# A change to a kernel

A Trainium2 kernel in raw Bass. Each change is traced through the code before it is run; then its result is given, and at the end why.

## The inputs

From the reference program:

~~~python
D_MODEL = 1024
BATCH = 1
SEQ = 128
DEPTH = 1
DEC_BATCH = 1
DEC_SEQ = 512
PAST_LEN = 128
GRID_W = 64
EPS = 1e-6
POOL_WIDTH = 256
POOL_GROUPS = 4
POOL_WINDOWS = (2, 4, 8, 16)
HYENA_WIDTH = 256
HYENA_BANDS = 16
HYENA_EMB = 1 + 2 * HYENA_BANDS
HYENA_FFN = 64
SCONV_WIDTH = 256
NA_HEADS = 8
NA_HEAD_DIM = 64
NA_WIDTH = NA_HEADS * NA_HEAD_DIM
NA_ROWS = 8
NA_COLS = 16
QBLK_COLS = 16
KBLK_COLS = 32
CTX_QBLK = 128
N_BRANCH = 4
IN_WIDTH = POOL_WIDTH + 3 * HYENA_WIDTH + 3 * SCONV_WIDTH + 3 * NA_WIDTH
MOE_GROUPS = 4
MOE_EXPERTS_PER_GROUP = 8
MOE_TOP_K = 2
MOE_D_FF = 256
kernel_name = 'hybrid_dit_step'
~~~

The reference program's inputs, by name, type and shape:

~~~text
x_prompt: float32 [1, 128, 1024]
x_sample: float32 [1, 512, 1024]
cache_k: float32 [1, 1, 128, 8, 64]
cache_v: float32 [1, 1, 128, 8, 64]
c: float32 [1, 1024]
c_ctx: float32 [1024]
w_ada: float32 [1, 1024, 6144]
b_ada: float32 [1, 6144]
norm_mix: float32 [1, 1024]
w_in: float32 [1, 1024, 3328]
w_gate: float32 [1, 1024, 4096]
b_gate: float32 [1, 4096]
pool_w: float32 [1, 4, 64, 64]
pool_scale: float32 [1, 256]
hyena_conv: float32 [1, 3, 768]
hyena_f1: float32 [1, 33, 64]
hyena_fb1: float32 [1, 64]
hyena_f2: float32 [1, 64, 64]
hyena_fb2: float32 [1, 64]
hyena_f3: float32 [1, 64, 256]
hyena_freq: float32 [1, 64]
hyena_decay: float32 [1, 256]
hyena_bias: float32 [1, 256]
sconv_w: float32 [1, 3, 256]
na_rpb: float32 [1, 8, 15, 31]
w_br_a: float32 [1, 256, 1024]
w_br_b: float32 [1, 256, 1024]
w_br_c: float32 [1, 256, 1024]
w_br_d: float32 [1, 512, 1024]
w_out: float32 [1, 1024, 1024]
norm_ffn: float32 [1, 1024]
w_route_group: float32 [1, 1024, 4]
b_route_group: float32 [1, 4]
w_route_exp: float32 [1, 4, 1024, 8]
b_route_exp: float32 [1, 4, 8]
w_e_gate: float32 [1, 4, 8, 1024, 256]
w_e_up: float32 [1, 4, 8, 1024, 256]
w_e_down: float32 [1, 4, 8, 256, 1024]
norm_final: float32 [1024]
~~~

## The kernel

This version passes the check below. Parts that the changes do not touch are left out, as marked.

~~~python
from contextlib import ExitStack
import numpy as np
import concourse.bass as bass
from concourse import mybir
F32 = mybir.dt.float32
U32 = mybir.dt.uint32
I32 = mybir.dt.int32
ALU = mybir.AluOpType
ACT = mybir.ActivationFunctionType
AX = mybir.AxisListType
P = 128
D = 1024
KD = D // P
TC, TL = 128, 512
T = TC + TL
NT = T // P
GRID_W = 64
HEADS, HD = 8, 64
NG, NE, FF = 4, 8, 256
EXPERTS = NG * NE
EPS = 1e-6
SCALE = HD ** -0.5
NEG = -1e30
PAD = 8
CPAD = PAD
LPAD = PAD + TC + PAD
WPAD = LPAD + TL + PAD
NBL, NBC = 3 * TL // 4, 3 * TC // 4
RPB_R, RPB_C = 15, 31
BROWS = 14
RPB_PAD = 64
CAP = 100
BLOCKS = -(-T // CAP)
LIST = BLOCKS * CAP
NPAIR = 2 * T
NOV = 16
W0 = 384
CW_ = 256
CHUNKS = [256, 512, 768, 1024, 1280, 1536, 0, 1792, 2048, 2304, 2560, 2816, 3072]
V_CHUNKS = (11, 12)
CHUNK_OF = {at // P + i: c for c, at in enumerate(CHUNKS) if c < 11 for i in range(2)}
SLOT = {t: n % 8 for n, t in enumerate([2, 3, 4, 5, 6, 7, 8, 9, 10, 11, 12, 13, 0, 1])}
BRANCHES = [(0, 0, 2), (2, 2, 2), (1, 1, 2), (3, 3, 4)]
def layout(items):
    at, out = 0, {}
    for name, n in items:
        out[name] = (at, at + n)
        at += n
    out["_"] = (0, at)
    return out
CB = layout([("ident", P), ("ones", P), ("before", P), ("window", GRID_W), ("negdist", NT), ("gid", NG),
             ("eid", NE), ("slot0", EXPERTS), ("pair", 2 * NT), ("invwin", 2), ("edge", 2 * 4 * PAD),
             ("eps", 1), ("thr", BLOCKS - 1), ("blk", 2 * (BLOCKS - 1)), ("iota", NOV), ("nopair", 1)])
CV = layout([("b_ada", 48), ("norm_mix", 8), ("b_gate", 32), ("norm_ffn", 8), ("pool_scale", 2),
             ("hyena_bias", 2), ("hyena_conv", 18), ("sconv_w", 6)])
CW = layout([("c", 16), ("fb1", 1), ("fb2", 1), ("freq", 1)])
def constants():
    f = np.float32
    blob = np.zeros((P, CB["_"][1]), f)
    def put(name, v):
        blob[:v.shape[0], CB[name][0]:CB[name][1]] = v
# ... lines 62 to 70 left out
    put("gid", np.tile(np.arange(NG) - 64.0, (P, 1)))
    put("eid", np.tile(np.arange(NE) - 64.0, (P, 1)))
    put("slot0", np.tile(np.arange(EXPERTS) * float(LIST), (P, 1)))
# ... lines 74 to 85 left out
    put("thr", np.tile(CAP * (np.arange(BLOCKS - 1) + 1.0), (P, 1)))
    e, b = i[:32, None], np.arange(BLOCKS - 1)[None, :] + 1
    put("blk", np.stack([e + 0 * b, e * LIST + b * CAP], 2).reshape(32, -1))
    put("iota", np.tile(np.arange(NOV), (P, 1)))
    put("nopair", np.full((P, 1), 2.0 * NPAIR))
    def odd_dft(L):
        n = 3 * L // 2
        a = 2 * np.pi * ((2 * np.arange(n // 2)[None, :] + 1) * np.arange(n)[:, None] % (2 * n)) / (2 * n)
        fwd = np.concatenate([np.cos(a[:L]), -np.sin(a[:L])], 1)
        b = a[L // 2:L // 2 + L].T * 1.0
        inv = np.concatenate([np.cos(b), -np.sin(b)], 0) * (2.0 / n)
        return fwd.astype(f), inv.astype(f)
# ... lines 98 to 104 left out
    def embed(L):
        t = np.arange(L, dtype=f)
        w = f(2.0 * np.pi / L) * t
        bands = np.linspace(1e-4, 15, 16, dtype=f)
        a = (w[:, None] * bands).astype(f)
        return np.concatenate([(t / f(L - 1))[:, None], np.cos(a), -np.sin(a)], 1).T
    z = np.concatenate([embed(TC), embed(TL)], 1).astype(f)
    lists = np.full((EXPERTS, LIST), 2.0 * NPAIR, f)
    return {"blob": blob, "dft": dft, "z": z, "lists": lists}
def make_steps():
    s = [("vec", 1), ("ada", 0), ("f1",), ("ada", 1), ("f2",), ("vec", 0), ("adaT", 0), ("ada", 2), ("f3", 0), ("f3", 1),
         ("adaT", 1), ("ada", 3), ("nrm",), ("adaT", 2), ("adaT", 3)]
    s += [("xT", t) for t in range(NT)]
    s += [("p", t) for t in (2, 3, 4, 5, 6, 7, 8, 9, 10, 11)] + [("uT", 0), ("uT", 1)]
    s += [("p", t) for t in (12, 13, 0, 1)] + [("dft", k) for k in range(4)]
    s += [("p", t) for t in range(14, 22)] + [("pw", 0), ("pw", 1), ("idft", 0), ("idft", 1)]
    s += [("v", t) for t in range(NT)] + [("krow",), ("ckT",)]
    n = 0
    for b in range(len(BRANCHES)):
        for dj in range(KD):
            att = n < 4 * NT
            if att:
                s += [("S", 2 * n), ("S", 2 * n + 1)]
            if 0 < n <= 4 * NT:
                s += [("OT", n - 1)]
            s += [("gate", b, dj)]
            if att:
                s += [("PT", 2 * n), ("PT", 2 * n + 1)]
            s += [("br", b, dj)]
            if att:
                s += [("O", n)]
            if n % 3 == 2 and n < 18:
                s += [("ada", 4 + n // 3)]
            if n % 3 == 0 and 0 < n <= 18:
                s += [("adaT", 3 + n // 3)]
            n += 1
        if b == 2:
            s += [("rows",)]
    for t in range(NT):
        s += [("out", t)]
        if t >= 1:
            s += [("hT", t - 1)]
        if t >= 2:
            s += [("route", t - 2)]
    s += [("hT", NT - 1), ("route", NT - 2), ("route", NT - 1)]
    s += [("ada", 10), ("pos",), ("count",), ("further",), ("lists",), ("ada", 11), ("turn",), ("adaT", 10),
          ("adaT", 11), ("rows2",)]
    return s
STEPS = make_steps()
AT = {s: n for n, s in enumerate(STEPS)}
assert len(AT) == len(STEPS)
def loads_of(step):
    k = step[0]
    if k == "ada":
        return [("ada", step[1], h) for h in range(2)]
    if k == "p":
        return [("win", CHUNK_OF[step[1]])]
    if k == "v":
        return [("win", c) for c in V_CHUNKS]
    if k == "gate":
        return [("gate", step[1], step[2] // 2)]
    if k == "br":
        return [("branch", step[1], i) for i in range(BRANCHES[step[1]][2] // 2)]
    if k == "out":
        return [("wout", i) for i in range(KD // 2)]
    return []
RING, HELD = 4, 2
SLOTF = 2048
LAST = {}
# ... lines 174 to 176 left out
LOADS = list(LAST.items())
PLACE, _used = {}, [[] for _ in range(RING + HELD)]
# ... lines 179 to 182 left out
    PLACE[_name] = (_slot, len(_used[_slot]) + 1, _used[_slot][-1] if _used[_slot] else None)
    _used[_slot].append(_last)
def job(m):
    n = m // 2
    return 2 * (n // NT) + m % 2, n % NT
def build(nc, I, O):
    with ExitStack() as ctx:
        def sb(name, n, parts=P, dt=F32):
            return ctx.enter_context(nc.sbuf_tensor(name, [parts, n], dt))
        def sem(name):
            return ctx.enter_context(nc.semaphore(name))
# ... lines 194 to 196 left out
        ada = sb("ada", 48 * 2)
        mod = sb("mod", 8 * KD)
        scT = sb("scT", 16)
# ... lines 200 to 204 left out
        RA = sb("hT_region", KD * T)
        RR = sb("ring_region", (RING + HELD) * SLOTF)
        RY = sb("mixer_region", 6 * T)
        RQ = sb("qkv_region", 12 * T)
        RP = sb("padded_region", 8 * WPAD)
        RD = sb("dft_region", 8 * NBL + 2 * NBC + 6 * TL + 2 * TC)
        RB = sb("bias_region", 2 * BROWS * GRID_W)
        RH = sb("hyena_region", 8800)
        def c_(name, parts=P):
            return cb[0:parts, CB[name][0]:CB[name][1]]
        def v_(name):
            return colv[:, CV[name][0]:CV[name][1]]
        ident = c_("ident")
        hT = RA[:, :].rearrange("p (k t) -> p k t", k=KD)
        ring = [RR[:, SLOTF * s:SLOTF * (s + 1)] for s in range(RING + HELD)]
# ... lines 220 to 232 left out
        decay = RQ[:, NT * D + T + 640:NT * D + T + 896]
        pt = RP[:, :].rearrange("p (s t) -> p s t", s=8)
        fl_n = 4 * 2 * NBL
        adr = [[RD[0:2, 512 * i:512 * (i + 1)] for i in range(2)],
               [RD[0:2, KD * T + 512 * i:KD * T + 512 * (i + 1)] for i in range(2)],
               [RQ[0:2, 512 * i:512 * (i + 1)] for i in range(2)]]
        def ada_row(c):
            return adr[0 if c < 4 else 1 if c < 10 else 2][c % 2]
        FLt = RD[:, 0:fl_n].rearrange("p (k f) -> p k f", k=4)
        FC = RD[:, fl_n:fl_n + 2 * NBC]
        il = fl_n + 2 * NBC
        IL = RD[:, il:il + 6 * TL].rearrange("p (k t) -> p k t", k=6)
        IC = RD[:, il + 6 * TL:il + 6 * TL + 2 * TC].rearrange("p (k t) -> p k t", k=2)
        merged = RD[:, 0:KD * T].rearrange("p (k t) -> p k t", k=KD)
        UF = RH[:, 0:2560].rearrange("p (t c) -> p t c", t=NT)
# ... lines 248 to 263 left out
        gate = RP[:, 4 * T:6 * T].rearrange("p (i t) -> p i t", i=2)
# ... lines 265 to 267 left out
        rowb = RH[:, 0:8 * D].rearrange("p (i d) -> p i d", i=8)
        h2row = RY[:, 0:2 * D].rearrange("p (i d) -> p i d", i=2)
        junk = RY[:, 2 * D:3 * D]
        g2rows = RQ[0:16, 2 * D:2 * D + P]
        pwb = ctx.enter_context(nc.sbuf_tensor("pool_w_blocks", [P, 2, P], F32))
        wA = small[:, 0:5]
        wB = small[:, 5:10]
# ... lines 275 to 278 left out
        def take(n):
            nonlocal b0
            b0 += n
            return RP[:, b0 - n:b0]
# ... lines 283 to 300 left out
        pair_ps = [ctx.enter_context(nc.psum_tensor(f"pair{i}", [P, 1024], F32)) for i in range(4)]
        rows_d = nc.dram_tensor("mod_rows", [64, P], F32, kind="Internal").ap()
        hid_d = nc.dram_tensor("h2_pairs", [NPAIR, D], F32, kind="Internal").ap()
        out_d = nc.dram_tensor("moe_pairs", [NPAIR, D], F32, kind="Internal").ap()
        rpb_d = nc.dram_tensor("rpb_by_column", [HEADS * RPB_R, GRID_W, GRID_W], F32, kind="Internal").ap()
        list_d = nc.dram_tensor("slot_lists", [EXPERTS * LIST, 1], F32, kind="Internal").ap()
# ... lines 307 to 311 left out
                             "pw_in", "route_in", "nfin_in"))
        rows_out, rows_in, list_init, list_out, idx_in = (
            sem(n) for n in ("rows_out", "rows_in", "list_init", "list_out", "idx_in"))
        rpb_out, cond_in, g2_out, g2_in = sem("rpb_out"), sem("cond_in"), sem("g2_out"), sem("g2_in")
        h2_out = [sem(f"h2_out{i}") for i in range(2)]
        x_again, kv_out, y_out = sem("x_again"), sem("kv_out"), sem("y_out")
        dve_own, act_own, pool_own = sem("dve_own"), sem("act_own"), sem("pool_own")
        (vec_done, scT_done, ssq_done, rms_done, xn_done, mod1_done, sin_in, sin_out, env_done, filt_done,
         abs_done, conv_done, u_done, hs_done, ysp_done, ya_pooled, yb_done, yc_done, padded_read, bias_ready01,
         bias_ready, exp_in, exp_out, merged_add, orow_done, mod_done, x1_done, ssq2_done, rms2_done,
         h2a_done, h2_done, gexp_in, gexp_out, mask_done, slots_done, flags_done, sel_done, list_ready) = (
            sem(n) for n in ("vec_done", "scT_done", "ssq_done", "rms_done", "xn_done", "mod1_done", "sin_in",
# ... lines 324 to 327 left out
                             "mask_done", "slots_done", "flags_done", "sel_done", "list_ready"))
        def ps(step):
            return pair_ps[AT[step] % 4]
        def computed(eng, step):
            eng.wait_ge(psum_full[AT[step] % 4], AT[step] // 4 + 1)
        def drained(eng, step):
            eng.wait_ge(psum_free[AT[step] % 4], AT[step] // 4 + 1)
        def frees(ins, step):
            ins.then_inc(psum_free[AT[step] % 4], 1)
        def loaded(eng, name):
            slot, nth, _ = PLACE[name]
            eng.wait_ge(ring_full[slot], 16 * nth)
            return ring[slot]
        class Own:
            def __init__(self, eng, s):
                self.eng, self.s, self.n = eng, s, 0
            def put(self, ins):
                self.n += 1
                ins.then_inc(self.s, 1)
            def wait(self):
                self.eng.wait_ge(self.s, self.n)
            def link(self, ins):
                self.put(ins)
                self.wait()
        wsets = [(RA[:, 0:2048], RA[:, 2048:4096], RD[:, 0:2048]),
                 (RD[:, 2048:4096], RD[:, 4096:6144], RH[:, 6144:8192]),
                 (RR[:, 0:2048], RR[:, 2048:4096], RR[:, 4096:6144]),
                 (RR[:, 6144:8192], RR[:, 8192:10240], RR[:, 10240:12288])]
        wsets = [(a.rearrange("p (k f) -> p k f", k=KD), b.rearrange("p (k f) -> p k f", k=KD),
                  c.rearrange("p (k n) -> p k n", k=2)) for a, b, c in wsets]
        SETS = len(wsets)
        BUFS = 4
# ... lines 360 to 365 left out
        w_full = [sem(f"expert_weights{i}") for i in range(SETS)]
        xg_full = [sem(f"gathered{i}") for i in range(BUFS)]
# ... lines 368 to 374 left out
        MX, MG, MD = pair_ps[0], pair_ps[1], pair_ps[2]
# ... lines 376 to 380 left out
        def n_further(eng):
            eng.wait_ge(list_ready, 1)
            return eng.value_load(ovi[0:1, 2 * NOV:2 * NOV + 1].bitcast(I32), min_val=0, max_val=NOV)
        @block.sync
        def _(sp):
            w_in, w_gate, w_out, w_ada = I["w_in"][0], I["w_gate"][0], I["w_out"][0], I["w_ada"][0]
            sp.dma_start(cb[:, :], I["blob"]).then_inc(blob_in, 16)
            for name, _ in LOADS:
# ... lines 389 to 408 left out
                if name == ("ada", 1, 1):
                    sp.dma_start(xrow[:, 0, :], I["x_prompt"][0]).then_inc(x_in, 16)
                    sp.dma_start(xrow[:, 1:NT, :], I["x_sample"][0].rearrange("(t p) d -> p t d", p=P)
                                 ).then_inc(x_in, 16)
                if name == ("branch", 3, 1):
                    computed(sp, ("O", 4 * NT - 1))
                    sp.wait_ge(kv_out, 32)
                    sp.dma_start(x1[:, 0, :], I["x_prompt"][0]).then_inc(x_again, 16)
                    sp.dma_start(x1[:, 1:NT, :], I["x_sample"][0].rearrange("(t p) d -> p t d", p=P)
                                 ).then_inc(x_again, 16)
            wg = I["w_e_gate"].rearrange("l g e (p k) f -> (l g e) p k f", p=P)
            wu = I["w_e_up"].rearrange("l g e (p k) f -> (l g e) p k f", p=P)
            wd = I["w_e_down"].rearrange("l g e (k p) n -> (l g e) p k n", p=P)
            def load_expert(e, s, done):
                for dst, src in zip(wsets[s], (wg, wu, wd)):
                    sp.dma_start(dst, src[e] if isinstance(e, int) else
                                 src[bass.ds(e, 1)].rearrange("a p k n -> (a p) k n")).then_inc(done, 16)
            computed(sp, ("route", NT - 1))
            load_expert(0, 0, w_full[0])
            sp.wait_ge(h2_done, NT)
            load_expert(1, 1, w_full[1])
            computed(sp, ("ada", 11))
            sp.wait_ge(xg_full[0], 16)
            load_expert(2, 2, w_full[2])
            load_expert(3, 3, w_full[3])
            with sp.Fori(1, EXPERTS // SETS) as i:
                for s in range(SETS):
                    sp.wait_ge(dn_full, i * SETS + (s + 1 - SETS))
                    load_expert(i * SETS + s, s, w_full[s])
            n = n_further(sp)
            sp.wait_ge(dn_full, EXPERTS)
            with sp.If(n > 0):
                with sp.Fori(0, n) as i:
                    sp.wait_ge(dn_full, EXPERTS + i)
                    e = sp.value_load(ovi[0:1, bass.ds(i, 1)].bitcast(I32), min_val=0, max_val=EXPERTS - 1)
                    load_expert(e, 0, ov_w)
            sp.wait_ge(scatters_done, 1)
            for t in range(NT):
                for s in range(2):
# ... lines 448 to 456 left out
        def _(pool):
# ... lines 458 to 486 left out
            def load_bias(h, done):
                for half in range(2):
                    at = h * RPB_R + 1 - half
                    src = rpb_d[at:at + BROWS].rearrange("r q c -> q r c")
                    pool.dma_start(bias[h][64 * half:64 * half + 64, :].rearrange("p (s c) -> p s c", s=BROWS),
                                   src).then_inc(done, 16)
            def mask_bias(h):
                w = c_("window").unsqueeze(1).to_broadcast([P, BROWS, GRID_W])
                b = bias[h].rearrange("p (s c) -> p s c", s=BROWS)
                return pool.tensor_tensor(b, b, w, ALU.add)
# ... lines 497 to 515 left out
            def mod_rows():
                computed(pool, ("O", 4 * NT - 1))
                drained(pool, ("rows",))
                pool.dma_start(rows_d[16:64, :], junk[0:48, 0:P]).then_inc(rows_out, 16)
                pool.wait_ge(rows_out, 16)
                rv = rows_d.rearrange("(i k) c -> i (k c)", k=KD)
                for i in range(2, 8):
                    pool.dma_start(rowb[:, i, :], rv[i].partition_broadcast(P)).then_inc(rows_in, 16)
            def router_weights():
                pool.dma_start(wroute[:, :, 0:NG], I["w_route_group"][0].rearrange("(k p) n -> p k n", p=P)
                               ).then_inc(route_in, 16)
                for g in range(NG):
                    pool.dma_start(wroute[:, :, NG + NE * g:NG + NE * (g + 1)],
                                   I["w_route_exp"][0, g].rearrange("(k p) n -> p k n", p=P)).then_inc(route_in, 16)
                pool.dma_start(rbias[:, 0:NG], I["b_route_group"][0].partition_broadcast(P)).then_inc(route_in, 16)
                pool.dma_start(rbias[:, NG:36], I["b_route_exp"][0].rearrange("g e -> (g e)").partition_broadcast(P)
                               ).then_inc(route_in, 16)
# ... lines 533 to 539 left out
            for t in range(NT):
                k = 0 if t == 0 else 1
                pool.wait_ge(h2a_done, t + 1)
                if t == 0:
                    pool.wait_ge(rows_in, 96)
                pool.tensor_tensor(h2row[:, t % 2, :], h2row[:, t % 2, :], rowb[:, 6 + k, :], ALU.add
                                   ).then_inc(h2_done, 1)
                pool.wait_ge(h2_done, t + 1)
                for s in range(2):
                    pool.dma_start(hid_d[s * T + t * P:s * T + (t + 1) * P, :], h2row[:, t % 2, :]
                                   ).then_inc(h2_out[t % 2], 16)
            pool.dma_start(fin_n, I["norm_final"].partition_broadcast(P)).then_inc(nfin_in, 16)
            for t in range(NT):
                computed(pool, ("hT", t))
# ... lines 554 to 557 left out
            for n in range(2 * NT):
                pool.indirect_dma_start(list_d, bass.IndirectOffsetOnAxis(ap=slotu[:, n:n + 1].bitcast(U32), axis=0),
                                        c_("pair")[:, n:n + 1], None).then_inc(list_out, 16)
            pool.wait_ge(list_out, 32 * NT)
            pool.dma_start(idxrow[0:EXPERTS, 0:CAP],
                           list_d.rearrange("(e t) a -> e (t a)", e=EXPERTS)[:, 0:CAP]).then_inc(idx_in, 16)
            def gather(e, b, idx_ap):
                pool.indirect_dma_start(xg[b], None, hid_d, bass.IndirectOffsetOnAxis(ap=idx_ap, axis=0),
                                        bounds_check=NPAIR - 1, oob_is_err=False).then_inc(xg_full[b], 16)
            def scatter(b, idx_ap):
                pool.indirect_dma_start(out_d, bass.IndirectOffsetOnAxis(ap=idx_ap, axis=0), yg[b], None,
                                        bounds_check=NPAIR - 1, oob_is_err=False).then_inc(y_sent[b], 16)
# ... lines 570 to 572 left out
            pool.wait_ge(h2_out[1], 32 * 2)
            pool.wait_ge(pool_own, own.n)
            for e in range(BUFS):
                gather(e, e, idxu[0:CAP, e:e + 1])
            def block_of(e, u):
                if e + BUFS <= EXPERTS:
                    pool.wait_ge(xT_full, e + 1)
                    gather(e + BUFS, u, idxu[0:CAP, e + BUFS:e + BUFS + 1])
                pool.wait_ge(dn_free, e + 1)
                scatter(u, idxu[0:CAP, e:e + 1])
            drained(pool, ("rows2",))
            pool.dma_start(rows_d[0:16, :], g2rows).then_inc(g2_out, 16)
            pool.wait_ge(g2_out, 16)
            for i in range(2):
                pool.dma_start(rowb[:, i, :],
                               rows_d[KD * i:KD * (i + 1), :].rearrange("k c -> (k c)").partition_broadcast(P)
                               ).then_inc(g2_in, 16)
            for e in range(EXPERTS):
                block_of(e, e % BUFS)
            def step_over():
                pool.sem_inc(pool_steps, 1)
            n = n_further(pool)
            for u in range(BUFS):
                pool.wait_ge(y_sent[u], 16 * EXPERTS // BUFS)
            pool.wait_ge(xg_full[0], 16 * (EXPERTS // BUFS + 1))
            with pool.If(n > 0):
                with pool.Fori(0, n) as i:
                    at = pool.value_load(ovi[0:1, bass.ds(i + NOV, 1)].bitcast(I32), min_val=0,
                                         max_val=EXPERTS * LIST - CAP)
                    pool.dma_start(idxo[0:CAP, 0:1], list_d[bass.ds(at, CAP), :]).then_inc(ov_idx_in, 16)
                    pool.wait_ge(ov_idx_ready, i + 1)
                    step_over()
# ... lines 605 to 607 left out
                    scatter(0, idxo[0:CAP, 1:2].bitcast(U32))
                    pool.wait_ge(y_sent[0], i * 16 + (16 * EXPERTS // BUFS + 16))
            pool.sem_inc(scatters_done, 1)
            pool.wait_ge(g2_in, 32)
            for t in range(NT):
                a = fin_d[t][:, 0, :]
                pool.wait_ge(fin_sum, t + 1)
                pool.tensor_tensor(a, a, rowb[:, min(t, 1), :], ALU.mult).then_inc(fin_g2, 1)
        @block.scalar
        def _(act):
            own = Own(act, act_own)
            act.wait_ge(pool_own, 1)
            act.dma_start(vrows[1][0:8, :], I["c_ctx"].rearrange("(r c) -> r c", c=P)).then_inc(cond_in, 16)
            act.dma_start(vrows[1][8:16, :], I["c"][0].rearrange("(r c) -> r c", c=P)).then_inc(cond_in, 16)
            for n, name in enumerate(("hyena_fb1", "hyena_fb2", "hyena_freq")):
                act.dma_start(vrows[1][16 + n:17 + n, 0:64], I[name]).then_inc(cond_in, 16)
            def squares():
                act.wait_ge(x_in, 32)
                for t in range(NT):
                    own.put(act.activation(RA[:, D * t:D * (t + 1)], xrow[:, t, :], ACT.Square,
                                           accum_out=ssq[:, t:t + 1]))
                own.wait()
                act.activation(rms, ssq, ACT.Sqrt, bias=c_("eps"), scale=1.0 / D).then_inc(rms_done, 1)
            def vec(i):
                st = ("vec", i)
                computed(act, st)
                n = (CV if i == 0 else CW)["_"][1]
                frees(act.activation((colv if i == 0 else colw)[:, 0:n], ps(st)[:, 0:n], ACT.Copy), st)
                if i == 1:
                    drained(act, st)
                    act.activation(scT[:, :], colw[:, 0:16], ACT.Silu).then_inc(scT_done, 1)
# ... lines 639 to 652 left out
            for st in STEPS:
                k = st[0]
                if k == "vec":
                    vec(st[1])
                elif k == "ada":
                    c = st[1]
                    computed(act, st)
                    if c in (4, 5):
                        computed(act, ("idft", 1))
                    frees(act.activation(ada_row(c), ps(st)[0:2, 0:512], ACT.Copy), st)
                    if c == 2:
                        squares()
# ... lines 665 to 749 left out
            def turned(e, u, first=False):
                act.wait_ge(xT_full, e + 1)
                if not first:
                    act.wait_ge(gu_full, e - 1)
                act.activation(xgT[u % 2][:, :, 0:CAP], MX[:, :].rearrange("p (k b) -> p k b", k=KD)[:, :, 0:CAP],
                               ACT.Copy).then_inc(xT_free, 1)
            def silu(e, u, first=False):
                act.wait_ge(gu_full, e + 1)
                if not first:
                    act.wait_ge(gu_free, e - 1)
                act.activation(sil[u % 2][:, :, 0:CAP],
                               MG[:, 0:512].rearrange("p (f b) -> p f b", f=4)[:, 0:2, 0:CAP], ACT.Silu
                               ).then_inc(sil_done, 1)
# ... lines 763 to 788 left out
        def _(dve):
# ... lines 790 to 793 left out
            def normalise():
                dve.wait_ge(rms_done, 1)
                link(dve.reciprocal(rstd, rms))
                for t in range(NT):
                    ts(xrow[:, t, :], xrow[:, t, :], rstd[:, t:t + 1], None, ALU.mult).then_inc(xn_done, 1)
            def conv3(dst, src, w):
                n = WPAD - 2 * PAD
                link(ts(dst[:, PAD:PAD + n], src[:, PAD - 1:PAD - 1 + n], w[0], None, ALU.mult))
                link(stt(dst[:, PAD:PAD + n], src[:, PAD:PAD + n], w[1], dst[:, PAD:PAD + n], ALU.mult, ALU.add))
                return stt(dst[:, PAD:PAD + n], src[:, PAD + 1:PAD + 1 + n], w[2], dst[:, PAD:PAD + n], ALU.mult,
                           ALU.add)
            def both(ap):
                return (ap[:, CPAD:CPAD + TC], ap[:, LPAD:LPAD + TL])
# ... lines 807 to 826 left out
                def taps(r):
                    return [w[:, 6 * k + r:6 * k + r + 1] for k in range(3)]
# ... lines 829 to 837 left out
            def short_conv(c):
                for t in (8 + c, 10 + c, 12 + c):
                    drained(dve, ("p", t))
                xc, bg, cg = (pt[:, SLOT[t + c], :] for t in (8, 10, 12))
                w = v_("sconv_w")
                link(tt(xc, xc, cg, ALU.mult))
                link(conv3(cg, xc, [w[:, 2 * k + c:2 * k + c + 1] for k in range(3)]))
                for s, d in enumerate((yT[:, 4 + c, 0:TC], yT[:, 4 + c, TC:T])):
                    tt(d, both(bg)[s], both(cg)[s], ALU.mult).then_inc(yc_done, 1)
            def pool_mixer(j):
                drained(dve, ("p", j))
                u = pt[:, SLOT[j], :]
                A, B = cvt[:, 0, :], cvt[:, 1, :]
# ... lines 851 to 888 left out
            def hyena_out(c):
                st = ("idft", c)
                computed(dve, st)
                outs = (yT[:, 2 + c, 0:TC], yT[:, 2 + c, TC:T])
                put(ts(outs[0], ps(st)[:, W0:W0 + TC], nrm[:, 2 * c:2 * c + 1], None, ALU.mult))
                frees(ts(outs[1], ps(st)[:, W0 + TC:1024], nrm[:, 2 * c + 1:2 * c + 2], None, ALU.mult), st)
                drained(dve, st)
                for s in range(2):
                    put(stt(outs[s], both(uc[:, c, :])[s], v_("hyena_bias")[:, c:c + 1], outs[s], ALU.mult, ALU.add))
                own.wait()
                put(tt(outs[0], outs[0], both(x0[:, c, :])[0], ALU.mult))
                tt(outs[1], outs[1], both(x0[:, c, :])[1], ALU.mult).then_inc(yb_done, 1)
# ... lines 901 to 924 left out
            def attention_out(n):
                st = ("O", n)
                computed(dve, st)
                dve.wait_ge(exp_out, 2 * n + 2)
                if n:
                    drained(dve, ("O", n - 1))
                link(dve.reciprocal(rsum, expsum))
                if n >= 1:
                    computed(dve, ("OT", n - 1))
                put(ts(orow[:, 0:HD], ps(st)[:, 0:HD], rsum[:, 0:1], None, ALU.mult))
                frees(ts(orow[:, HD:P], ps(st)[:, HD:P], rsum[:, 1:2], None, ALU.mult), st)
            def merge(b, dj):
                st = ("br", b, dj)
                n = b * KD + dj
                computed(dve, st)
                drained(dve, ("gate", b, dj))
                if b == 0:
                    if n == 0:
                        computed(dve, ("idft", 1))
                    frees(tt(merged[:, dj, :], ps(st)[:, W0:1024], gate[:, n % 2, :], ALU.mult), st)
                    return
                if n > KD:
                    dve.wait_ge(merged_add, n - KD)
                frees(tt(gtmp, ps(st)[:, W0:1024], gate[:, n % 2, :], ALU.mult), st)
            def ada_columns(c):
                st = ("adaT", c)
                computed(dve, st)
                b = v_("b_ada")[:, 4 * c:4 * c + 4].unsqueeze(2).to_broadcast([P, 4, 2])
                if c == 0:
                    drained(dve, ("vec", 0))
                frees(tt(ada[:, 8 * c:8 * c + 8].rearrange("p (m k) -> p m k", k=2),
                         ps(st)[:, 0:8].rearrange("p (m k) -> p m k", k=2), b, ALU.add), st)
            def col(part, k):
                return ada[:, 16 * part:16 * part + 16].rearrange("p (m k) -> p k m", k=2)[:, k, :]
            for st in STEPS:
# ... lines 960 to 962 left out
                elif k == "f3":
# ... lines 964 to 970 left out
                    f = UF[:, ts_:ts_ + n, 256:512]
                    stt(env[:, ts_:ts_ + n, :], f, -1.0, f, ALU.mult, ALU.max).then_inc(abs_done, 1)
                elif k == "nrm":
                    computed(dve, st)
                    frees(dve.reciprocal(nrm, ps(st)[:, 0:4]), st)
                elif k == "adaT":
                    if st[1] == 2:
                        normalise()
                    ada_columns(st[1])
                    if st[1] == 3:
                        drained(dve, st)
                        for kind in range(2):
                            stt(a1[:, kind, :], col(1, kind), 1.0, v_("norm_mix"), ALU.add, ALU.mult
                                ).then_inc(mod1_done, 1)
                elif k == "xT":
                    t = st[1]
                    kind = 0 if t == 0 else 1
                    dve.wait_ge(mod1_done, 2)
# ... lines 989 to 1009 left out
                elif k == "O":
                    attention_out(st[1])
                elif k == "br":
                    merge(st[1], st[2])
                elif k == "rows":
                    mv = mod[:, :].rearrange("p (i m) -> p i m", m=KD)
                    drained(dve, ("adaT", 9))
                    for kind in range(2):
                        put(dve.tensor_copy(mv[:, 2 + kind, :], col(2, kind)))
                        put(stt(mv[:, 4 + kind, :], col(4, kind), 1.0, v_("norm_ffn"), ALU.add, ALU.mult))
                        dve.tensor_copy(mv[:, 6 + kind, :], col(3, kind)).then_inc(mod_done, 1)
                    computed(dve, st)
                    frees(dve.tensor_copy(junk[0:48, 0:P], ps(st)[0:48, 0:P]), st)
                elif k == "rows2":
                    mv = mod[:, :].rearrange("p (i m) -> p i m", m=KD)
                    drained(dve, ("adaT", 11))
                    put(dve.tensor_copy(mv[:, 0, :], col(5, 0)))
                    dve.tensor_copy(mv[:, 1, :], col(5, 1)).then_inc(mod_done, 1)
                    computed(dve, st)
                    frees(dve.tensor_copy(g2rows, ps(st)[0:16, 0:P]), st)
                elif k == "out":
                    t = st[1]
                    kind = 0 if t == 0 else 1
                    computed(dve, st)
                    if t == 0:
                        dve.wait_ge(rows_in, 96)
                        dve.wait_ge(x_again, 32)
                        dve.wait_ge(rows_out, 16)
                    tmp = h2row[:, t % 2, :]
                    if t >= 2:
# ... lines 1040 to 1058 left out
                    def first_max(vals, top, n, ids, scratch, out):
                        link(dve.tensor_reduce(top, vals, AX.X, ALU.max))
                        link(tt(out, vals, top.unsqueeze(2).to_broadcast([P, NT, n]), ALU.is_equal))
                        idb = ids.unsqueeze(1).to_broadcast([P, NT, n])
                        link(tt(scratch, out, idb, ALU.mult))
                        link(dve.tensor_reduce(r5[11], scratch, AX.X, ALU.min))
                        link(tt(out, r5[11].unsqueeze(2).to_broadcast([P, NT, n]), idb, ALU.is_equal))
# ... lines 1066 to 1128 left out
            def hidden(e, u, first=False):
                dve.wait_ge(sil_done, e + 1)
                if not first:
                    dve.wait_ge(dn_full, e - 1)
                tt(hid[u % 2][:, :, 0:CAP], MG[:, 512:1024].rearrange("p (f b) -> p f b", f=4)[:, 0:2, 0:CAP],
                   sil[u % 2][:, :, 0:CAP], ALU.mult).then_inc(gu_free, 1)
            def result(e, u, i, first=False):
                dve.wait_ge(dn_full, e + 1)
                if not first:
                    dve.wait_ge(y_sent[u], i * 16)
                dve.tensor_copy(yg[u], MD[0:CAP, :]).then_inc(dn_free, 1)
# ... lines 1140 to 1179 left out
        def _(pe):
            mm = pe.matmul
            def wide(ps_, lhsT, rhs, start, stop, m=P):
                mm(ps_[0:m, W0:W0 + TC], lhsT, rhs[:, 0:TC], start=start, stop=stop)
                return mm(ps_[0:m, W0 + TC:1024], lhsT, rhs[:, TC:T], start=start, stop=stop)
            def turn(out, in_, n=P):
                return pe.transpose(out, in_, ident[0:n, 0:n])
            def attention_s(m):
                h, t = job(m)
                a, j = HD * (h % 2), h // 2
                q = qT[a:a + HD, j, P * t:P * (t + 1)]
                keys = kT[a:a + HD, j, 0:TC] if t == 0 else ckT[a:a + HD, j, :]
                ins = mm(p_[:, W0:W0 + TC], q, keys, start=True, stop=True)
                if t:
                    ins = mm(p_[:, W0 + TC:1024], q, kT[a:a + HD, j, TC:T], start=True, stop=True)
                return ins
            for n, st in enumerate(STEPS):
# ... lines 1197 to 1221 left out
                            for t in tl:
                                ins = mm(p_[:, 2 * c + kind:2 * c + kind + 1], env[:, t, P * c:P * (c + 1)],
                                         c_("ones")[:, 0:1], start=(t == tl[0]), stop=(t == tl[-1]))
                elif k == "ada":
                    if st[1] == 0:
                        pe.wait_ge(scT_done, 1)
                    sc = scT[:, :].rearrange("p (c k) -> p k c", c=2)
# ... lines 1229 to 1241 left out
                        ins = turn(p_[:, P * kt:P * (kt + 1)], xrow[:, t, P * kt:P * (kt + 1)])
                elif k == "p":
                    t = st[1]
                    w = loaded(pe, loads_of(st)[0]).rearrange("p (k n) -> p k n", k=KD)
                    at = P * t - CHUNKS[CHUNK_OF[t]]
                    if t == 2:
                        for t_ in range(NT):
# ... lines 1249 to 1326 left out
                    ins = turn(p_[:, 0:P], orow)
                elif k == "gate":
                    b, dj = st[1:]
                    w = loaded(pe, loads_of(st)[0]).rearrange("p (k n) -> p k n", k=KD)
                    at = P * (dj % 2)
                    for kt in range(KD):
                        ins = wide(p_, w[:, kt, at:at + P], hT[:, kt, :], kt == 0, kt == KD - 1)
# ... lines 1334 to 1348 left out
                        src = (yaT, ycT, ybT, qT)[b][:, min(i, 1) if b < 3 else i, :]
                        ins = wide(p_, w[:, i % 2, P * dj:P * (dj + 1)], src, i == 0, i == kb - 1)
                elif k == "rows":
                    pe.wait_ge(mod_done, 2)
                    ins = turn(p_[0:48, 0:P], mod[:, 16:64])
                elif k == "rows2":
                    pe.wait_ge(mod_done, 3)
                    ins = turn(p_[0:16, 0:P], mod[:, 0:16])
                elif k == "out":
                    t = st[1]
                    if t == 0:
# ... lines 1360 to 1406 left out
            def turn_x(e, u, arrivals):
                pe.wait_ge(xg_full[u], arrivals)
                if not isinstance(e, int) or e:
                    pe.wait_ge(xT_free, e)
                for kt in range(KD):
                    ins = turn(MX[:, P * kt:P * kt + CAP], xg[u].rearrange("r (p k) -> r k p", k=KD)[:, kt, :], CAP)
                ins.then_inc(xT_full, 1)
            def up(e, u, s, arrived, weights, turned):
                pe.wait_ge(arrived, weights)
                pe.wait_ge(xT_free, turned)
                if not isinstance(e, int) or e:
                    pe.wait_ge(gu_free, e)
                for g, w in enumerate(wsets[s][0:2]):
                    for f in range(2):
                        for kt in range(KD):
                            ins = mm(MG[:, 512 * g + P * f:512 * g + P * f + CAP], w[:, kt, P * f:P * (f + 1)],
                                     xgT[u][:, kt, 0:CAP], start=(kt == 0), stop=(kt == KD - 1))
                ins.then_inc(gu_full, 1)
            def down(e, u, s):
                pe.wait_ge(gu_free, e + 1)
                if not isinstance(e, int) or e:
                    pe.wait_ge(dn_free, e)
                for half in range(2):
                    for f in range(2):
                        ins = mm(MD[0:CAP, 512 * half:512 * (half + 1)], hid[u][:, f, 0:CAP],
                                 wsets[s][2][:, f, 512 * half:512 * (half + 1)], start=(f == 0), stop=(f == 1))
                ins.then_inc(dn_full, 1)
# ... lines 1434 to 1453 left out
_INS = ["x_prompt", "x_sample", "cache_k", "cache_v", "c", "c_ctx", "w_ada", "b_ada", "norm_mix", "w_in", "w_gate",
# ... lines 1455 to 1458 left out
_OUTS = [(1, TC, D), (1, TL, D), (1, 1, TC, HEADS, HD), (1, 1, TC, HEADS, HD)]
def kernel(**inputs):
# ... lines 1461 to 1470 left out
    for name, a in given.items():
        arrays[f"in_{name}"] = a
        aps[name] = nc.dram_tensor(f"in_{name}", a.shape, _mybir.dt.from_np(a.dtype), kind="ExternalInput").ap()
    outs = [nc.dram_tensor(f"out_{i}", shape, F32, kind="ExternalOutput").ap() for i, shape in enumerate(_OUTS)]
# ... lines 1475 to 1478 left out
~~~

## The check

Each version is built for the chip and then run in the instruction-level simulator with its race detector on. The run must end, and the outputs must be finite and agree with the reference within bounds. A version can fail by a data race, a semaphore race, a deadlock, NaN or inf, wrong values, a read of memory that it has not written, or a refusal by the build. The simulator fills memory that was never written with NaN and refuses most reads of bytes that still belong to an earlier tile. The race detector takes semaphore waits and drains, with what follows from them, as order. Queue order serves between TensorE's matmuls and transposes, except in the row-tile case below; on another engine it does not order a compute instruction's write after an earlier compute instruction's read, whatever the distance. It also counts as data races, when nothing orders them, two engines on one PSUM bank and 32-partition quadrant, reads included; two matmuls from different row tiles of one tiling mode into one bank and quadrant; and two Pool instructions in which different Q7 cores both read or both write the same 16 partitions, the cores being counted from each operand's start partition. A wait on an engine's compute instruction covers its earlier compute instructions. Most reads of SBUF or PSUM bytes last written under another tensor's name are refused, padding included.

## Change 1, to the kernel above

~~~diff
--- before.py
+++ after.py
@@ -133,10 +133,8 @@
             s += [("br", b, dj)]
             if att:
                 s += [("O", n)]
-            if n % 3 == 2 and n < 18:
+            if n % 3 == 2 and n < 3 * KD:
                 s += [("ada", 4 + n // 3)]
-            if n % 3 == 0 and 0 < n <= 18:
-                s += [("adaT", 3 + n // 3)]
             n += 1
         if b == 2:
             s += [("rows",)]
@@ -147,8 +145,7 @@
         if t >= 2:
             s += [("route", t - 2)]
     s += [("hT", NT - 1), ("route", NT - 2), ("route", NT - 1)]
-    s += [("ada", 10), ("pos",), ("count",), ("further",), ("lists",), ("ada", 11), ("turn",), ("adaT", 10),
-          ("adaT", 11), ("rows2",)]
+    s += [("pos",), ("count",), ("further",), ("lists",), ("turn",)]
     return s
 STEPS = make_steps()
 AT = {s: n for n, s in enumerate(STEPS)}
@@ -162,7 +159,9 @@
     if k == "v":
         return [("win", c) for c in V_CHUNKS]
     if k == "gate":
-        return [("gate", step[1], step[2] // 2)]
+        n = step[1] * KD + step[2]
+        early = [("ada", 4 + n // 3, h) for h in range(2)] if n % 3 == 0 and n < 3 * KD else []
+        return early + [("gate", step[1], step[2] // 2)]
     if k == "br":
         return [("branch", step[1], i) for i in range(BRANCHES[step[1]][2] // 2)]
     if k == "out":
@@ -233,11 +232,10 @@
         decay = RQ[:, NT * D + T + 640:NT * D + T + 896]
         pt = RP[:, :].rearrange("p (s t) -> p s t", s=8)
         fl_n = 4 * 2 * NBL
-        adr = [[RD[0:2, 512 * i:512 * (i + 1)] for i in range(2)],
-               [RD[0:2, KD * T + 512 * i:KD * T + 512 * (i + 1)] for i in range(2)],
-               [RQ[0:2, 512 * i:512 * (i + 1)] for i in range(2)]]
+        adr = [RD[0:2, 512 * i:512 * (i + 1)] for i in range(2)]
         def ada_row(c):
-            return adr[0 if c < 4 else 1 if c < 10 else 2][c % 2]
+            return adr[c % 2]
+        apart = RH[:, 8192:8704].rearrange("p (h n) -> p h n", h=2)
         FLt = RD[:, 0:fl_n].rearrange("p (k f) -> p k f", k=4)
         FC = RD[:, fl_n:fl_n + 2 * NBC]
         il = fl_n + 2 * NBC
@@ -268,7 +266,6 @@
         rowb = RH[:, 0:8 * D].rearrange("p (i d) -> p i d", i=8)
         h2row = RY[:, 0:2 * D].rearrange("p (i d) -> p i d", i=2)
         junk = RY[:, 2 * D:3 * D]
-        g2rows = RQ[0:16, 2 * D:2 * D + P]
         pwb = ctx.enter_context(nc.sbuf_tensor("pool_w_blocks", [P, 2, P], F32))
         wA = small[:, 0:5]
         wB = small[:, 5:10]
@@ -312,7 +309,7 @@
                              "pw_in", "route_in", "nfin_in"))
         rows_out, rows_in, list_init, list_out, idx_in = (
             sem(n) for n in ("rows_out", "rows_in", "list_init", "list_out", "idx_in"))
-        rpb_out, cond_in, g2_out, g2_in = sem("rpb_out"), sem("cond_in"), sem("g2_out"), sem("g2_in")
+        rpb_out, cond_in, ada_summed = sem("rpb_out"), sem("cond_in"), sem("modulation_summed")
         h2_out = [sem(f"h2_out{i}") for i in range(2)]
         x_again, kv_out, y_out = sem("x_again"), sem("kv_out"), sem("y_out")
         dve_own, act_own, pool_own = sem("dve_own"), sem("act_own"), sem("pool_own")
@@ -349,10 +346,10 @@
             def link(self, ins):
                 self.put(ins)
                 self.wait()
-        wsets = [(RA[:, 0:2048], RA[:, 2048:4096], RD[:, 0:2048]),
-                 (RD[:, 2048:4096], RD[:, 4096:6144], RH[:, 6144:8192]),
-                 (RR[:, 0:2048], RR[:, 2048:4096], RR[:, 4096:6144]),
-                 (RR[:, 6144:8192], RR[:, 8192:10240], RR[:, 10240:12288])]
+        wsets = [(RR[:, 0:2048], RR[:, 2048:4096], RR[:, 4096:6144]),
+                 (RR[:, 6144:8192], RR[:, 8192:10240], RR[:, 10240:12288]),
+                 (RA[:, 0:2048], RA[:, 2048:4096], RD[:, 0:2048]),
+                 (RD[:, 2048:4096], RD[:, 4096:6144], RH[:, 6144:8192])]
         wsets = [(a.rearrange("p (k f) -> p k f", k=KD), b.rearrange("p (k f) -> p k f", k=KD),
                   c.rearrange("p (k n) -> p k n", k=2)) for a, b, c in wsets]
         SETS = len(wsets)
@@ -423,13 +420,12 @@
                 for dst, src in zip(wsets[s], (wg, wu, wd)):
                     sp.dma_start(dst, src[e] if isinstance(e, int) else
                                  src[bass.ds(e, 1)].rearrange("a p k n -> (a p) k n")).then_inc(done, 16)
+            computed(sp, ("out", NT - 1))
+            load_expert(0, 0, w_full[0])
+            load_expert(1, 1, w_full[1])
             computed(sp, ("route", NT - 1))
-            load_expert(0, 0, w_full[0])
+            load_expert(2, 2, w_full[2])
             sp.wait_ge(h2_done, NT)
-            load_expert(1, 1, w_full[1])
-            computed(sp, ("ada", 11))
-            sp.wait_ge(xg_full[0], 16)
-            load_expert(2, 2, w_full[2])
             load_expert(3, 3, w_full[3])
             with sp.Fori(1, EXPERTS // SETS) as i:
                 for s in range(SETS):
@@ -516,10 +512,10 @@
             def mod_rows():
                 computed(pool, ("O", 4 * NT - 1))
                 drained(pool, ("rows",))
-                pool.dma_start(rows_d[16:64, :], junk[0:48, 0:P]).then_inc(rows_out, 16)
+                pool.dma_start(rows_d, junk[0:64, 0:P]).then_inc(rows_out, 16)
                 pool.wait_ge(rows_out, 16)
                 rv = rows_d.rearrange("(i k) c -> i (k c)", k=KD)
-                for i in range(2, 8):
+                for i in range(8):
                     pool.dma_start(rowb[:, i, :], rv[i].partition_broadcast(P)).then_inc(rows_in, 16)
             def router_weights():
                 pool.dma_start(wroute[:, :, 0:NG], I["w_route_group"][0].rearrange("(k p) n -> p k n", p=P)
@@ -541,7 +537,7 @@
                 k = 0 if t == 0 else 1
                 pool.wait_ge(h2a_done, t + 1)
                 if t == 0:
-                    pool.wait_ge(rows_in, 96)
+                    pool.wait_ge(rows_in, 128)
                 pool.tensor_tensor(h2row[:, t % 2, :], h2row[:, t % 2, :], rowb[:, 6 + k, :], ALU.add
                                    ).then_inc(h2_done, 1)
                 pool.wait_ge(h2_done, t + 1)
@@ -580,13 +576,6 @@
                     gather(e + BUFS, u, idxu[0:CAP, e + BUFS:e + BUFS + 1])
                 pool.wait_ge(dn_free, e + 1)
                 scatter(u, idxu[0:CAP, e:e + 1])
-            drained(pool, ("rows2",))
-            pool.dma_start(rows_d[0:16, :], g2rows).then_inc(g2_out, 16)
-            pool.wait_ge(g2_out, 16)
-            for i in range(2):
-                pool.dma_start(rowb[:, i, :],
-                               rows_d[KD * i:KD * (i + 1), :].rearrange("k c -> (k c)").partition_broadcast(P)
-                               ).then_inc(g2_in, 16)
             for e in range(EXPERTS):
                 block_of(e, e % BUFS)
             def step_over():
@@ -608,7 +597,6 @@
                     scatter(0, idxo[0:CAP, 1:2].bitcast(U32))
                     pool.wait_ge(y_sent[0], i * 16 + (16 * EXPERTS // BUFS + 16))
             pool.sem_inc(scatters_done, 1)
-            pool.wait_ge(g2_in, 32)
             for t in range(NT):
                 a = fin_d[t][:, 0, :]
                 pool.wait_ge(fin_sum, t + 1)
@@ -654,11 +642,9 @@
                 k = st[0]
                 if k == "vec":
                     vec(st[1])
-                elif k == "ada":
+                elif k == "ada" and st[1] < 4:
                     c = st[1]
                     computed(act, st)
-                    if c in (4, 5):
-                        computed(act, ("idft", 1))
                     frees(act.activation(ada_row(c), ps(st)[0:2, 0:512], ACT.Copy), st)
                     if c == 2:
                         squares()
@@ -946,8 +932,29 @@
                 if n > KD:
                     dve.wait_ge(merged_add, n - KD)
                 frees(tt(gtmp, ps(st)[:, W0:1024], gate[:, n % 2, :], ALU.mult), st)
-            def ada_columns(c):
-                st = ("adaT", c)
+            def sum_third(c, part):
+                sc = scT[:, :].rearrange("p (c k) -> p c k", c=2)
+                work = [(h, kt, kind) for h in range(2) for kt in range(KD) for kind in range(2)]
+                each = -(-len(work) // 3)
+                own.wait()
+                for h, kt, kind in work[each * part:each * (part + 1)]:
+                    w = ring[PLACE["ada", c, h][0]].rearrange("p (k n) -> p k n", k=KD)
+                    if kt + kind == 0:
+                        loaded(dve, ("ada", c, h))
+                        if c > 4:
+                            computed(dve, ("ada", c - 1))
+                    acc = w[:, 0, :] if kind else apart[:, h, :]
+                    if kt == 0:
+                        own.wait()
+                        put(ts(acc, w[:, 0, :], sc[:, kind, 0:1], None, ALU.mult))
+                    else:
+                        dve.wait_ge(dve_own, own.n - (kt > 1))
+                        put(stt(acc, w[:, kt, :], sc[:, kind, kt:kt + 1], acc, ALU.mult, ALU.add))
+                if part == 2:
+                    own.wait()
+                    dve.sem_inc(ada_summed, 1)
+            def ada_columns(st):
+                c = st[1]
                 computed(dve, st)
                 b = v_("b_ada")[:, 4 * c:4 * c + 4].unsqueeze(2).to_broadcast([P, 4, 2])
                 if c == 0:
@@ -976,12 +983,14 @@
                 elif k == "adaT":
                     if st[1] == 2:
                         normalise()
-                    ada_columns(st[1])
+                    ada_columns(st)
                     if st[1] == 3:
                         drained(dve, st)
                         for kind in range(2):
                             stt(a1[:, kind, :], col(1, kind), 1.0, v_("norm_mix"), ALU.add, ALU.mult
                                 ).then_inc(mod1_done, 1)
+                elif k == "ada" and st[1] >= 4:
+                    ada_columns(st)
                 elif k == "xT":
                     t = st[1]
                     kind = 0 if t == 0 else 1
@@ -1010,29 +1019,28 @@
                 elif k == "O":
                     attention_out(st[1])
                 elif k == "br":
+                    n = st[1] * KD + st[2]
+                    if n < 3 * KD:
+                        sum_third(4 + n // 3, n % 3)
                     merge(st[1], st[2])
                 elif k == "rows":
                     mv = mod[:, :].rearrange("p (i m) -> p i m", m=KD)
-                    drained(dve, ("adaT", 9))
+                    drained(dve, ("ada", 11))
                     for kind in range(2):
+                        put(dve.tensor_copy(mv[:, kind, :], col(5, kind)))
                         put(dve.tensor_copy(mv[:, 2 + kind, :], col(2, kind)))
                         put(stt(mv[:, 4 + kind, :], col(4, kind), 1.0, v_("norm_ffn"), ALU.add, ALU.mult))
-                        dve.tensor_copy(mv[:, 6 + kind, :], col(3, kind)).then_inc(mod_done, 1)
+                        put(dve.tensor_copy(mv[:, 6 + kind, :], col(3, kind)))
+                    own.wait()
+                    dve.sem_inc(mod_done, 1)
                     computed(dve, st)
-                    frees(dve.tensor_copy(junk[0:48, 0:P], ps(st)[0:48, 0:P]), st)
-                elif k == "rows2":
-                    mv = mod[:, :].rearrange("p (i m) -> p i m", m=KD)
-                    drained(dve, ("adaT", 11))
-                    put(dve.tensor_copy(mv[:, 0, :], col(5, 0)))
-                    dve.tensor_copy(mv[:, 1, :], col(5, 1)).then_inc(mod_done, 1)
-                    computed(dve, st)
-                    frees(dve.tensor_copy(g2rows, ps(st)[0:16, 0:P]), st)
+                    frees(dve.tensor_copy(junk[0:64, 0:P], ps(st)[0:64, 0:P]), st)
                 elif k == "out":
                     t = st[1]
                     kind = 0 if t == 0 else 1
                     computed(dve, st)
                     if t == 0:
-                        dve.wait_ge(rows_in, 96)
+                        dve.wait_ge(rows_in, 128)
                         dve.wait_ge(x_again, 32)
                         dve.wait_ge(rows_out, 16)
                     tmp = h2row[:, t % 2, :]
@@ -1222,6 +1230,15 @@
                             for t in tl:
                                 ins = mm(p_[:, 2 * c + kind:2 * c + kind + 1], env[:, t, P * c:P * (c + 1)],
                                          c_("ones")[:, 0:1], start=(t == tl[0]), stop=(t == tl[-1]))
+                elif k == "ada" and st[1] >= 4:
+                    pe.wait_ge(ada_summed, st[1] - 3)
+                    for h, name in enumerate([("ada", st[1], h) for h in range(2)]):
+                        sums = [apart[:, h, :], loaded(pe, name)[:, 0:CW_]]
+                        for m in range(CW_ // P):
+                            for kind in range(2):
+                                at = 2 * (CW_ // P * h + m) + kind
+                                ins = mm(p_[:, at:at + 1], sums[kind][:, P * m:P * (m + 1)], c_("ones")[:, 0:1],
+                                         start=True, stop=True)
                 elif k == "ada":
                     if st[1] == 0:
                         pe.wait_ge(scT_done, 1)
@@ -1349,11 +1366,8 @@
                         src = (yaT, ycT, ybT, qT)[b][:, min(i, 1) if b < 3 else i, :]
                         ins = wide(p_, w[:, i % 2, P * dj:P * (dj + 1)], src, i == 0, i == kb - 1)
                 elif k == "rows":
-                    pe.wait_ge(mod_done, 2)
-                    ins = turn(p_[0:48, 0:P], mod[:, 16:64])
-                elif k == "rows2":
-                    pe.wait_ge(mod_done, 3)
-                    ins = turn(p_[0:16, 0:P], mod[:, 0:16])
+                    pe.wait_ge(mod_done, 1)
+                    ins = turn(p_[0:64, 0:P], mod[:, 0:64])
                 elif k == "out":
                     t = st[1]
                     if t == 0:
~~~

### Trace

**Step 1. The hunks, in order.**
- `make_steps`: ("ada", 4..11) now sit at n = 2, 5, ..., 23. The adaT steps above 3, the tail ada steps and "rows2" go. All later AT numbers move, and for some of them the PSUM pair choice moves too.
- `loads_of`: a gate step with n % 3 == 0 and n < 24 returns two ada names, then the gate name.
- `adr` shrinks to two rows in RD. `apart` is new, RH[8192:8704]. `g2rows` goes.
- Semaphores g2_out and g2_in go, and ada_summed comes.
- `wsets` is permuted: sets 0 and 1 are in RR, sets 2 and 3 in RA, RD and RH.
- SP: the first expert loads follow ("out", NT-1), ("route", NT-1) and h2_done.
- Pool: `mod_rows` moves 64 rows and fills eight rowb rows. rows_in becomes 128. The rows2 block and the g2_in wait go.
- ACT: it only copies ada 0 to 3.
- DVE: `sum_third` is new and writes `apart` and plane 0 of a ring slot. `ada_columns` takes the step. "rows" is widened.
- PE: a new ada branch sums over partitions by matmul with ones. "rows" turns 64 columns.

**Step 2. Step counts and tail ada.** The n values 2, 5, ..., 23 give c = 4, ..., 11. n = 23 is the last gate of b = 2, and "rows" follows it. DVE waits `drained(dve, ("ada", 11))` before it reads `col(5, ..)`, so all 48 columns exist there. Closed.

**Step 3. The split of the sums.** `work` has 2*8*2 = 32 items and `each` is 11.
- Part 0 takes items 0..10: h = 0, kt 0..4 for both kinds and kt 5 for kind 0.
- Part 1 takes 11..21, which ends inside h = 1. Part 2 takes 22..31.
- At kt = 0, kind 0 reads `w[:, 0, :]` and writes `apart`. Kind 1 then does `own.wait()` and overwrites `w[:, 0, :]` in place.
- At kt = 1 each stt waits for own.n. For kt > 1 it waits for own.n - 1. The same accumulator was written two instructions back, so that wait covers it.
- Each part opens with `own.wait()`. The end does `own.wait()`, then `dve.sem_inc(ada_summed, 1)`.

The DVE chain by itself is ordered.

**Step 4. PE's ada branch.** PE waits for ada_summed >= c - 3, which is 1 for c = 4 and 8 for c = 11. The column is `2 * (2h + m) + kind`, values 0..7. `ada_columns` reads `ps(st)[:, 0:8]` as m, k, which agrees. The operands are fp32 in SBUF, the output is PSUM, and each column is its own start/stop. TensorE may do this. Reuse of `apart` by sum 5 waits on `computed(dve, ("ada", c - 1))`. For c = 4, DVE has passed `hyena_out`; earlier owners of RH[8192:8704] are in lines left out.

**Step 5. Who else indexes `loads_of`?** The function now returns for gate n = 0 the list [("ada", 4, 0), ("ada", 4, 1), ("gate", 0, 0)]. The PE gate branch has no hunk and still reads:

`w = loaded(pe, loads_of(st)[0]).rearrange("p (k n) -> p k n", k=KD)`

At n = 0 this is ("ada", 4, 0), not ("gate", 0, 0). At n = 1 the list has one name and the right slot is used. At n = 3 it is ("ada", 5, 0), at n = 12 ("ada", 8, 0), at n = 21 ("ada", 11, 0). The slot has the same 2048-element shape and the rearrangement is the same, so the build sees nothing wrong. Eight gate products out of 32 use w_ada columns in place of w_gate. `merge` multiplies branch outputs by `gate[:, n % 2, :]`, so `merged` is wrong for dj 0, 3, 6 (b = 0), 1, 4, 7 (b = 1) and 2, 5 (b = 2). The values stay finite.

**Step 6. Does that misdirected read also meet a writer?** `sum_third(4 + n // 3, 0)` runs on DVE in the "br" of the same n, ahead of `merge`. Its second item writes `w[:, 0, :]` of that very slot. The question is whether the gate's matmuls are ordered before it.

Take n = 21 (b = 2, dj = 5), beyond the attention part, since att needs n < 20 and OT needs n <= 20. The steps are gate(2,5), br(2,5). PE's gate reads `w[:, kt, 128:256]` of ("ada", 11, 0) for kt = 0..7. DVE at br(2,5) does:
- `own.wait()`, which concerns only DVE's own instructions;
- `loaded(dve, ("ada", 11, 0))`, a ring_full wait on SP's DMA, whose slot wait concerns earlier occupants;
- `computed(dve, ("ada", 10))`, a PE step at n = 20, before gate(2,5);
- then `put(ts(acc, ...))` with acc = `w[:, 0, :]` for kind 1.

`computed(dve, st)` and `drained(dve, ("gate", b, dj))` stand in `merge`, which is called after `sum_third`. So no wait before the write covers PE's gate(2,5). In the other direction, PE looks at ada_summed only at ("ada", 11), two gates later. The read of plane 0 and its overwrite are unordered.

**Step 7. The same place for smaller n.** At n = 0, 3, ..., 18 the PT steps lie between gate and br on PE. A DVE wait on PT would order the gate first; whether DVE or ACT takes PT is in the softmax lines left out. The n = 21 case does not depend on it, since no PT step exists there. Gate steps are drained before `merge` by another engine, as `drained(dve, ("gate", ...))` implies.

**Step 8. Remaining places.**
- "rows": `put` on every copy, `own.wait()`, one sem_inc and PE waiting for 1 agree. The 64 x 128 transpose output goes to junk[0:64] and Pool drains the step before its DMA.
- rows_in: eight DMAs of 16 give 128, and both waiters ask for 128.
- Expert sets 0 and 1 lie in RR. `computed(sp, ("out", NT - 1))` covers PE's last ring reads. Set 3 covers rowb rows 6 and 7, and `h2_done >= NT` precedes it.
- Set 2 lies in RA and RD[0:2048]. It follows ("route", NT-1) and so the last out reads of merged; the route operand lines are left out.
- Ring order: `LOADS` keeps first insertion with the last use, so an ada slot stays held until its ada step. The placement lines are partly left out, and no cycle shows.
- Removal of the g2_in wait: rowb rows 0 and 1 are covered by Pool's own rows_in wait of 128.

**Step 9. Weighing.** Two results follow from the unchanged `loads_of(st)[0]`. The gate products are wrong on every schedule, which would be seen when outputs are compared. The same read overlaps DVE's in-place sum with no wait between them at n = 21, and the race detector goes by waits, not by timing. It meets that pair while the program runs, before any comparison. The forecast is a data race on the ring slot of ("ada", c, 0), with wrong values as the fault behind it.

Verdict before the run: it fails with a data race (chance of passing: 3 in 100).

### Result

The version failed with a data race.

~~~text
RaceCondition: Single-core race (core 0)
WRITE(ring_region) without proper synchronization with prior op READ(ring_region) which is PE instruction #641, but this WRITE is only synchronized with PE instructions through #639.
Prior Instruction I-4057 :  PE Matmult out=[dt.float32@pair1_set+512:[[1024, 128], [1, 512]]] in=[dt.float32@hT_region_set+128:[[5120, 128], [1, 512]], dt.float32@ring_region_set+2048:[[12288, 128], [1, 128]]] start_tensor_calc=True stop_tensor_calc=False tile_size=(128, 128) tile_position=(0, 0) 
Current Instruction I-1741 : DVE TensorScalarPtr wait:S[dve_own]>=75 out=[dt.float32@ring_region_set+2048:[[12288, 128], [1, 256]]] in=[dt.float32@ring_region_set+2048:[[12288, 128], [1, 256]], dt.float32@scT_set+8:[[16, 128], [1, 1]]] op0=AluOpType.mult reverse0=False op1=AluOpType.bypass reverse1=False apply_transpose=False is_tensor_scalar_addr=False is_scalar_tensor_tensor=False is_tensor_tensor_scan=False negate_second_output=False  update:S[dve_own]++1
~~~

## Trying a fix

Steps 5 and 6 found it. I-4057 (PE #641) is the gate matmul reading ring_region+2048 through `loads_of(st)[0]`; I-1741 is `sum_third`'s kind 1 write of that plane, ordered only through #639. Offset +2048 without +128 means even dj, so not step 6's n = 21.

~~~diff
--- before.py
+++ after.py
@@ -1345,5 +1345,5 @@
                 elif k == "gate":
                     b, dj = st[1:]
-                    w = loaded(pe, loads_of(st)[0]).rearrange("p (k n) -> p k n", k=KD)
+                    w = loaded(pe, loads_of(st)[-1]).rearrange("p (k n) -> p k n", k=KD)
                     at = P * (dj % 2)
                     for kt in range(KD):
~~~

The gate name is last in every gate list, so all 32 gate products read w_gate again and leave the slots that `sum_third` overwrites. Both the race and the wrong products go. No space or count changes. The risk is a second fault so far hidden: earlier owners of `apart`, the early fill of rowb rows 0 and 1, or the dropped wait before the ring's expert loads, all resting on left-out lines. A pass is the likelier outcome. Chance of passing: 77 in 100.

The patched version passed the check.

The pass confirms that the gate's stale index caused the reported race; no chip ran it. It does not test each gate step alone. The patch cures the fault and adds no wait: the gate now reads its own w_gate slot, and no overlap or part of the change is given up. "p" also uses `loads_of(st)[0]`, but its list has one name and needs no mending. The forecast's named risks rested on left-out lines.

## Why change 1 failed

The message fits gate(0,0). That step has number 61, and 61 % 4 = 1 gives pair1. Of the other even-dj cases only n = 12 also uses pair1, and `dve_own` >= 75 excludes it, because four full sums alone make 128 puts.

The rule comes from the check: only semaphore waits and drains, with what follows from them, order a write after another engine's read. The passing kernel had one name per gate, and no printed line there computes into the ring while gates still read it.

By the code a chip would be harmed: eight gate products use w_ada data whatever the timing (not run).

The trace in hindsight. Steps 5 and 6 decided it: the stale `loads_of(st)[0]`, then DVE's in-place write with no wait on the gate.

Step 9 is false in "It meets that pair" (n = 21). The reported read has `at` = 0, while dj = 5 gives `at` = 128; the pair reported is n = 0. The n = 21 race still follows from the printed lines (not run separately).

Step 7 left n = 0 to 18 open on the left-out softmax lines. The message settles n = 0: the PT steps gave DVE no cover before its write.

The recounts in steps 2, 3 and 5 hold. The wrong gate weights are gone in the patched version too. Step 4's earlier owners of `apart` and step 8's route operands and ring placement rested on left-out lines; the patched version's pass leaves no checker objection there.

To carry over. When a change makes a list-returning helper yield extra names ahead of the old one, check every `[0]` use of it. When an engine starts writing into a buffer that was only loaded and read, check which wait covers each other engine's read before that write.
